# A change to a kernel

A Trainium2 kernel in raw Bass. Each change is traced through the code before it is run; then its result is given, and at the end why.

## The inputs

From the reference program:

~~~python
D_MODEL = 1024
BATCH = 1
SEQ = 512
DEPTH = 1
DEC_BATCH = 8
DEC_SEQ = 4
PAST_LEN = 2048
PAGE_SIZE = 128
D_MIX = D_MODEL
NSA_WIDTH = D_MIX // 2
GM_WIDTH = D_MIX - NSA_WIDTH
HEAD_DIM = 64
N_HEADS = NSA_WIDTH // HEAD_DIM
N_KV = 2
HPG = N_HEADS // N_KV
KV_WIDTH = N_KV * HEAD_DIM
L_BLK = 64
N_SEL = 16
WINDOW = 512
WIN_QBLK = 128
SEL_QBLK = 16
CMP_HIDDEN = 2 * HEAD_DIM
GM_DIM = 64
GM_GROUPS = GM_WIDTH // GM_DIM
CHUNK = 128
N_EGROUPS = 4
EXPERTS_PER_GROUP = 4
N_EXPERTS = N_EGROUPS * EXPERTS_PER_GROUP
TOP_K = 2
EXPERT_HIDDEN = 512
N_PROJ = NSA_WIDTH + 6 * KV_WIDTH + 3 * N_HEADS + 2 * GM_WIDTH
EPS = 1e-6
NEG_INF = -1e30
kernel_name = 'hymba_gmlp_nsa_hmoe_step'
~~~

The reference program's inputs, by name, type and shape:

~~~text
x_prompt: float32 [1, 512, 1024]
x_sample: float32 [8, 4, 1024]
cache_cmp_kv: float32 [1, 160, 128, 2, 2, 64]
cache_sel_kv: float32 [1, 160, 128, 2, 2, 64]
state_win_kv: float32 [1, 8, 512, 2, 2, 64]
page_table: int32 [8, 16]
norm1_g: float32 [1, 1024]
w_in: float32 [1, 1024, 2328]
pe_cmp: float32 [1, 2, 64, 64]
w_cmp1: float32 [1, 2, 4096, 128]
w_cmp2: float32 [1, 2, 128, 64]
gm_ln_g: float32 [1, 8, 64]
gm_ln_b: float32 [1, 8, 64]
w_spatial: float32 [1, 8, 128, 128]
b_spatial: float32 [1, 8, 128]
out_norm_g: float32 [1, 1024]
w_out: float32 [1, 1024, 1024]
norm2_g: float32 [1, 1024]
w_router_group: float32 [1, 1024, 4]
b_router_group: float32 [1, 4]
w_router_expert: float32 [1, 1024, 16]
b_router_expert: float32 [1, 16]
w_gate_e: float32 [1, 16, 1024, 512]
w_up_e: float32 [1, 16, 1024, 512]
w_down_e: float32 [1, 16, 512, 1024]
final_norm_g: float32 [1024]
~~~

## The kernel

This version passes the check below. Parts that the changes do not touch are left out, as marked.

~~~python
from contextlib import ExitStack
import numpy as np
import concourse.bass as bass
from concourse import mybir
F32 = mybir.dt.float32
I32 = mybir.dt.int32
U32 = mybir.dt.uint32
ALU = mybir.AluOpType
ACT = mybir.ActivationFunctionType
AX = mybir.AxisListType.X
P = 128
D = 1024
# ... lines 13 to 17 left out
PT = SEQ // P
TILES = PT + 1
# ... lines 20 to 31 left out
BLK_Q, BLK_KC, BLK_KW, BLK_V, BLK_U = range(5)
# ... lines 33 to 119 left out
    earlier = (i[None, :] < i[:, None]).astype(np.float32).reshape(1, -1)
    return c, alibi, np.repeat(earlier, P, 0)
def hybrid_layer(nc, t, o):
    scratch_h2 = nc.dram_tensor("h2_rows", (TOK, D), F32, kind="Internal").ap()
    scratch_x3 = nc.dram_tensor("x3_rows", (TOK + CAP, D), F32, kind="Internal").ap()
    with ExitStack() as ctx:
# ... lines 126 to 128 left out
        def sem(name):
            if name not in sems:
                sems[name] = ctx.enter_context(nc.semaphore(name))
            return sems[name]
# ... lines 133 to 167 left out
        pb = [ctx.enter_context(nc.psum_tensor(f"pb{i}", [P, 512], F32)) for i in range(8)]
# ... lines 169 to 230 left out
                if ahead is not None:
                    ahead(*unit(*u))
            turn(0, 0, 0)
            first(*unit(0, 0, 0))
            turn(1, 0, 1)
            first(*unit(1, 0, 1))
            turn(2, 1, 0)
            last(*unit(0, 0, 0))
            first(*unit(2, 1, 0))
            turn(3, 1, 1)
            last(*unit(1, 0, 1))
            with eng.Fori(1, E // 2 - 1) as m:
                first(*unit(2 * m + 1, m, 1))
                turn(2 * m + 2, m + 1, 0)
                last(*unit(2 * m, m, 0))
                first(*unit(2 * m + 2, m + 1, 0))
                turn(2 * m + 3, m + 1, 1)
                last(*unit(2 * m + 1, m, 1))
            first(*unit(E - 1, E // 2 - 1, 1))
            last(*unit(E - 2, E // 2 - 1, 0))
            last(*unit(E - 1, E // 2 - 1, 1))
        def rows_of(g):
            return slice(64 * g, 64 * g + 64)
        def page_numbers(eng, first):
            return [eng.value_load(pages[0:1, first + j:first + j + 1], min_val=0, max_val=NPOOL - 1) for j in range(PAGES)]
        def load_pages(eng, numbers, table, dst, name, part=slice(0, 256)):
            for j, page in enumerate(numbers):
                eng.dma_start(dst[:, 256 * j + part.start:256 * j + part.stop],
                              table[bass.ds(page, 1), :, part].rearrange("o p n -> (o p) n")).then_inc(sem(name), 16)
        KEYS, VALUES = slice(0, 128), slice(128, 256)
# ... lines 261 to 269 stand in the diff
                  for h in range(0, HPG, heads_at_once[i])]
        LAST = len(groups) - 1
        AFTER_SCORES = {5: [("turned", 0, 0)], 6: [("turned", 0, 2)], 19: [("turned", 1, 0)], 20: [("turned", 1, 2)]}
        AFTER_ALL = {0: [("selected", 0, 0)], 1: [("selected", 0, 1)], 2: [("selected", 0, 2)], 3: [("selected", 0, 3)],
                     5: [("turned", 0, 1)], 6: [("turned", 0, 3)], 7: [("values", 0, 0)],
                     8: [("small", 1, 0), ("window", 1, 0)], 10: [("importance", 1, 0)], 11: [("window_turned", 1, 0)],
                     14: [("selected", 1, 0)], 15: [("selected", 1, 1)], 16: [("selected", 1, 2)], 17: [("selected", 1, 3)],
                     19: [("turned", 1, 1)], 20: [("turned", 1, 3)], 21: [("values", 1, 0)]}
        units_before = [sum(G * len(hs) for _, _, hs in groups[:s]) for s in range(len(groups) + 1)]
        def pair_ended(s):
            i, br_, hs = groups[s]
            return 2 * i + br_ if hs[-1] == HPG - 1 else None
        block = ctx.enter_context(nc.Block())
        @block.sync
        def _(sp):
            def load(dst, src, name):
                sp.dma_start(dst, src).then_inc(sem(name), 16)
            def w_in(nb):
                a, b = CUT[nb]
                dst = ring[:, WIN_SLOT[nb], WIN_AT[nb]:WIN_AT[nb] + KD * (b - a)].rearrange("p (k n) -> p k n", k=KD)
                load(dst, t["w_in"][:, a:b].rearrange("(k p) n -> p k n", p=P), "ring_in%d" % WIN_SLOT[nb])
            cmp_dst = ring[:, 2:4, :].rearrange("p s n -> p (s n)")
            load(vec[:, 0:KD], t["g1"], "g1_in")
            a, b = CUT[BLK_Q]
            wv = ring[:, WIN_SLOT[BLK_Q], 0:KD * (b - a)].rearrange("p (k n) -> p k n", k=KD)
# ... lines 295 to 300 stand in the diff
            load(pe[:, :, :], t["pe"], "pe_in")
            load(w2[:, :, :], t["w2"], "pe_in")
# ... lines 303 to 309 stand in the diff
            load(tabs[0:NS, 2560:2816], t["ws_s"], "gm_in")
            load(bst, t["bs_t"], "gm_in")
            load(bss, t["bs_s"], "gm_in")
            load(distance, t["alibi"][:, 0:512], "alibi_in")
            sp.wait_ge(sem("proj_done"), TILES)
            w_in(BLK_KW)
            numbers = page_numbers(sp, 32)
            sp.wait_ge(sem("cmp_mm"), 2)
            load_pages(sp, numbers, t["cmp_pages"], cmp_dst, "cmp_in_sp")
            sp.wait_ge(sem("proj_done"), 2 * TILES)
            w_in(BLK_V)
            numbers = page_numbers(sp, 64)
            sp.wait_ge(sem("cmp_mm"), 4)
            load_pages(sp, numbers, t["cmp_pages"], cmp_dst, "cmp_in_sp")
            numbers = page_numbers(sp, 96)
            sp.wait_ge(sem("cmp_mm"), 6)
            load_pages(sp, numbers, t["cmp_pages"], cmp_dst, "cmp_in_sp")
            sp.wait_ge(sem("proj_done"), 4 * TILES)
            w_in(BLK_U)
            def state(hf):
                load(ring[:, STATE_SLOT[hf], :].rearrange("p (q n) -> p q n", q=HALF),
                     t["win"][hf * HALF:(hf + 1) * HALF].rearrange("q p n -> p q n"),
                     "ring_in%d" % STATE_SLOT[hf])
            def selected(hf, part=slice(0, 256), held=None):
                for q in range(0, HALF, 2):
                    load_pages(sp, held[q] if hf else page_numbers(sp, PAGES * q), t["sel_pages"], ring[:, SEL_SLOT[q], :],
                               "sel_in%d" % q, part)
            wo = ring[:, 4:6, :].rearrange("p s n -> p (s n)").rearrange("p (k n) -> p k n", k=KD)
            def w_out(half):
                k = KD // 2 * half
# ... lines 340 to 411 left out
        def _(te):
            def mm(out, lhsT, rhs, start=True, stop=True):
                return nc.tensor.matmul(out, lhsT, rhs, start=start, stop=stop)
            def position_bias():
                te.wait_ge(sem("pacc_ready"), 1)
                te.wait_ge(sem("cst_in"), 16)
                for c in range(2):
                    ins = mm(pb[7][:, 500 + c:501 + c], pacc[:, c, :], ones[:, 0:1])
                ins.then_inc(sem("peb_mm"), 1)
            def compress(s):
                last = s == 3
                te.wait_ge(sem("cmp_in_sp"), 16 * PAGES * (s + 1))
                te.wait_ge(sem("cmp_in_po"), 16 * PAGES * (s + 1))
                if s == 0:
                    te.wait_ge(sem("w1_in"), 16)
                    te.wait_ge(sem("proj_out"), TILES)
                else:
                    te.wait_ge(sem("hc_ready"), 2 * s)
                count = 2 * PAGES
                if last:
                    te.wait_ge(sem("turn_out"), 2 * TILES)
                    count += PT
                raw = ring[:, 2:5, :].rearrange("p s n -> p (s n)")[:, 0:256 * count].rearrange(
                    "p (j c l n) -> p c l j n", j=count, c=2, l=32)
                for c in range(2):
                    for l in range(32):
                        ins = mm(pb[6 + c][:, 0:4 * count], w1[:, c, l, :], raw[:, c, l, :, :], l == 0, l == 31)
                    ins.then_inc(sem("cmp_mm"), 1)
            def compress_last():
                te.wait_ge(sem("hc_ready"), 8)
                te.wait_ge(sem("pcmp_h"), 2)
                hcv = hc.rearrange("p c (j g n) -> p c j g n", g=G, n=2)
                for g in range(G):
                    mm(pb[6][64 * g:64 * g + 64, 0:256], w2[:, 0, :], hcv[:, 0, :, g, :])
                for b in range(NB):
                    for g in range(G):
                        r = 32 * (b // HALF)
                        ins = mm(pb[7][r:r + 32, 128 * (b % HALF) + 64 * g:128 * (b % HALF) + 64 * g + 64],
                                 hc[:, 1, 64 * b + 32 * g:64 * b + 32 * g + 32], w2[:, 1, :])
                ins.then_inc(sem("comp_mm"), 1)
            turn = {BLK_Q: 4, BLK_KC: 3, BLK_KW: 1}
            def lanes(hf):
                return [(slice(32 * q, 32 * q + 32), hf * HALF + q) for q in range(HALF)]
            def project(n):
                nb, i = divmod(n, TILES)
# ... lines 457 to 463 stand in the diff
                if i == PT:
                    cols = (b - a) // 4
                    for k in range(KD):
                        for j in range(4):
                            ins = mm(bank[NS * j:NS * j + NS, 0:cols], xT[:, k, SEQ:TOK],
                                     wv[:, k, cols * j:cols * j + cols], k == 0, k == KD - 1)
                    ins.then_inc(sem("proj_done"), 1)
                    return
                for k in range(KD):
                    ins = mm(bank[:, 0:b - a], xT[:, k, i * P:i * P + P], wv[:, k, :], k == 0, k == KD - 1)
                ins.then_inc(sem("proj_done"), 1)
            def turned(n):
                nb, i = divmod(n, TILES)
                rows = ROWS[i]
                t = n - BLK_Q * TILES
# ... lines 479 to 485 stand in the diff
                    elif nb == BLK_KC:
                        src = stk[0:rows, i % 4, 128 * m:128 * m + 128] if m < 2 else kvn[0:rows, i, 0:128]
                    else:
                        src = kvn[0:rows, i, 256:384]
                    ins = nc.tensor.transpose(bank[:, 128 * m:128 * m + rows], src, ident[0:rows, 0:rows])
                ins.then_inc(sem("turned"), 1)
            def small_scores(hf):
                te.wait_ge(sem("qbd_ready"), 1)
                te.wait_ge(sem("comp_ready"), 2)
                te.wait_ge(sem("proj_out"), 4 * TILES)
                te.wait_ge(sem("gate_ready"), 1)
                after(te, "samp_o", hf)
                out = pb[SMALL]
                for r, b in lanes(hf):
                    mm(out[r, 0:32], qbd[:, b, :], kcs[:, 32 * b:32 * b + 32])
                for r, b in lanes(hf):
                    mm(out[r, 32:64], qbd[:, b, :], kwT[:, SEQ:TOK])
                for r, b in lanes(hf):
                    mm(out[r, 64:96], qbd[:, b, :], ksT[:, SEQ:TOK])
                mm(out[:, 96:120], cst[0:32, C_SG + hf * P:C_SG + (hf + 1) * P], gates[0:32, PT, :]
                   ).then_inc(sem("samp_small"), 1)
            def window_scores(hf):
                te.wait_ge(sem("ring_in%d" % STATE_SLOT[hf]), STATE_LOADS[hf])
                for q, (r, b) in enumerate(lanes(hf)):
                    ins = mm(pb[STREAM][r, :], qbd[:, b, :], ring[:, STATE_SLOT[hf], 1024 * q:1024 * q + 512])
                ins.then_inc(sem("samp_win"), 1)
            def importance(hf):
                te.wait_ge(sem("pc_norm"), hf + 1)
                mm(pb[SMALL][:, 0:32], cst[:, C_HS:C_HS + P], small[:, 96:128])
                te.wait_ge(sem("win_biased"), hf + 1)
# ... lines 516 to 565 left out
            def sampled(piece, hf, m):
# ... lines 567 to 576 left out
                elif piece == "turned":
# ... lines 578 to 633 left out
                if hs[0] == 0:
                    te.wait_ge(sem("pcv_ready"), 4)
                    if pair >= 1:
                        te.wait_ge(sem("oT_ready"), pair)
                n = P * len(hs)
                for m in range(i + 1):
                    for g in range(G):
                        col = 128 + 256 * b + 64 * g
                        ins = mm(pb[6][rows_of(g), P * hs[0]:P * hs[0] + n], kvn[:, m, col:col + 64],
                                 pts[s % 2][:, g, n * m:n * m + n], m == 0, m == i)
                ins.then_inc(sem("pv_mm"), 1)
            def turn_results(pair):
                te.wait_ge(sem("oT_ready"), pair + 1)
                if pair >= 1:
                    te.wait_ge(sem("combined"), pair)
                for h in range(HPG):
                    ins = nc.tensor.transpose(pb[7][:, P * h:P * h + P], oT[:, P * h:P * h + P], ident)
                ins.then_inc(sem("o_turned"), 1)
            wq = ring[:, WIN_SLOT[BLK_Q], 0:KD * W].rearrange("p (k n) -> p k n", k=KD)
            for k in range(KD):
                te.wait_ge(sem("first_in%d" % PIECE_OF[k]), 32)
                te.wait_ge(sem("xg_ready"), k + 1)
                for i in range(PT):
                    ins = mm(pb[i][:, :], xT[:, k, i * P:i * P + P], wq[:, k, :], k == 0, k == KD - 1)
                    if k == KD - 1:
                        ins.then_inc(sem("proj_done"), 1)
            te.wait_ge(sem("ss_ready"), 1)
            for i in range(PT):
                mm(pb[6][:, i:i + 1], sq[0][:, P * i:P * i + P], small[:, 0:1])
            for j in range(4):
# ... lines 664 to 689 stand in the diff
            compress_last()
            te.wait_ge(sem("turn_out"), 3 * TILES)
            te.wait_ge(sem("hrep_ready"), 1)
            for g in range(G):
                mm(pb[4][64 * g:64 * g + 64, 0:PBLK], w2[:, 0, :], hp[:, 0, PBLK * g:PBLK * (g + 1)])
            for half in range(2):
                ins = mm(pb[4][64 * half:64 * half + 64, 64:128], hrep, w2[:, 1, :])
            ins.then_inc(sem("comp_mm"), 1)
            project(4 * TILES + 1)
            small_scores(0)
            compressed_scores(0)
            window_scores(0)
            project(4 * TILES + 2)
            compressed_turned(0)
            importance(0)
            project(4 * TILES + 3)
            compressed_scores(1)
            project(4 * TILES + 4)
            te.wait_ge(sem("proj_out"), 5 * TILES)
            te.wait_ge(sem("gm_ready"), 3)
            te.wait_ge(sem("comp_ready"), 2)
            for g in range(GM):
                mm(pb[(0, 1, 4, 5)[g // 2]][:, 256 * (g % 2):256 * (g % 2) + 256], wst[:, g, :], vn[:, 0:PT, 64 * g:64 * g + 64])
                ins = mm(pb[6][0:NS, 64 * g:64 * g + 64], wss[:, g, :], vn[0:NS, PT, 64 * g:64 * g + 64])
            ins.then_inc(sem("gm_mm"), 1)
            compressed_turned(1)
            window_turned(0)
            compressed_values(0)
            for v in range(LAST + 5):
                if v <= LAST:
# ... lines 720 to 825 left out
            def gate_up(e, n, par, turn):
                te.wait_ge(sem("xt_ready"), 2 * n + 2)
                after(te, "h_ready", n)
                for slots, bank, weights, done in ((WG, 2, "wg_in", "g_mm"), (WU, 3, "wu_in", "u_mm")):
                    te.wait_ge(sem(weights + "%d" % par), 16 * (turn + 1))
                    wv = ring[:, slots[par], :].rearrange("p (k f) -> p k f", k=KD)
                    for f in range(FE):
                        for k in range(KD):
                            ins = mm(pb[bank][:, CAP * f:CAP * f + CAP], wv[:, k, P * f:P * f + P],
# ... lines 835 to 858 left out
        def _(act):
# ... lines 860 to 865 left out
            def compress(s):
                for c in range(2):
                    act.wait_ge(sem("cmp_mm"), 2 * s + c + 1)
                    bank = pb[6 + c]
                    if c == 0:
                        A(hc[:, c, P * s:P * s + P], bank[:, 0:128], ACT.Gelu_apprx_tanh,
                          bias=peb[:, c:c + 1]).then_inc(sem("hc_ready"), 1)
                        continue
                    for b in range(2):
                        at = P * s + 64 * b
                        ins = A(hc[:, c, at:at + 64].rearrange("p (g j n) -> p j g n", g=G, n=2),
                                bank[:, 64 * b:64 * b + 64].rearrange("p (j g n) -> p j g n", g=G, n=2),
                                ACT.Gelu_apprx_tanh, bias=peb[:, c:c + 1])
                    ins.then_inc(sem("hc_ready"), 1)
            def samples_projected(nb, n, bank):
                if nb == BLK_Q:
                    act.wait_ge(sem("turned"), PT - 1)
                elif nb == BLK_KC:
                    act.wait_ge(sem("turned"), TILES + 1)
                    act.wait_ge(sem("kvc_first"), 16)
                for j in range(4):
                    r = slice(NS * j, NS * j + NS)
                    if nb >= BLK_V:
                        ins = A((vn, ug)[nb - BLK_V][0:NS, PT, P * j:P * j + P], bank[r, 0:P], ACT.Gelu_apprx_tanh,
                                scale=rtok[r, PT:TILES])
                    elif nb == BLK_Q:
                        g, h = j // 2, 2 * (j % 2)
                        ins = A(stg[0:NS, n % 2, :].rearrange("p (h g d) -> p g h d", h=HPG, g=G)[:, g, h:h + 2],
                                bank[r, 0:P].rearrange("p (h d) -> p h d", h=2), ACT.Copy, scale=rsq[r, PT:TILES])
                    elif nb == BLK_KC:
                        dst = stk[0:NS, 0, P * j:P * j + P] if j < 2 else kvn[0:NS, PT, P * (j - 2):P * (j - 1)]
                        ins = A(dst, bank[r, 0:P], ACT.Copy, scale=rtok[r, PT:TILES])
                    else:
                        keys = min(70 * j + 70, 256) - 70 * j
                        ins = A(kvn[0:NS, PT, 256 + 70 * j:256 + 70 * j + keys], bank[r, 0:keys], ACT.Copy,
                                scale=rtok[r, PT:TILES])
                        if j == 3:
                            ins = A(gates[0:NS, PT, :], bank[r, keys:70], ACT.Copy, scale=rtok[r, PT:TILES])
                ins.then_inc(sem("proj_out"), 1)
            def projected(n):
                nb, i = divmod(n, TILES)
                rows = ROWS[i]
                act.wait_ge(sem("proj_done"), n + 1)
                bank = bank_of(n)
                if i == PT:
                    samples_projected(nb, n, bank)
                elif nb >= BLK_V:
                    A((vn, ug)[nb - BLK_V][0:rows, i, :], bank[0:rows, :], ACT.Gelu_apprx_tanh, scale=rtok[0:rows, i:i + 1]).then_inc(sem("proj_out"), 1)
                elif nb == BLK_Q:
                    if i >= 2:
                        act.wait_ge(sem("turned"), i - 1)
                    for g in range(G):
                        ins = A(stg[0:rows, n % 2, :].rearrange("p (h g d) -> p g h d", h=HPG, g=G)[:, g],
                                bank[0:rows, :].rearrange("p (g h d) -> p g h d", h=HPG, g=G)[:, g],
                                ACT.Copy, scale=rsq[0:rows, i:i + 1])
                    ins.then_inc(sem("proj_out"), 1)
                elif nb == BLK_KC:
                    if i == 0:
                        act.wait_ge(sem("turned"), TILES)
                    A(stk[0:rows, i % 4, :], bank[0:rows, 0:256], ACT.Copy, scale=rtok[0:rows, i:i + 1])
                    A(kvn[0:rows, i, 0:256], bank[0:rows, 256:512], ACT.Copy, scale=rtok[0:rows, i:i + 1]).then_inc(sem("proj_out"), 1)
                else:
                    A(kvn[0:rows, i, 256:512], bank[0:rows, 0:256], ACT.Copy, scale=rtok[0:rows, i:i + 1])
                    A(gates[0:rows, i, :], bank[0:rows, 256:280], ACT.Copy, scale=rtok[0:rows, i:i + 1]).then_inc(sem("proj_out"), 1)
# ... lines 930 to 954 left out
            def sampled(piece, hf, m):
# ... lines 956 to 965 left out
                elif piece == "turned":
                    selected_turned(hf, m)
            def compressed_exp(c):
                act.wait_ge(sem("pcx_ready"), c + 1)
                A(xc, xc, ACT.Exp, scale=-1.0).then_inc(sem("pce_ready"), 1)
            def compressed_out(c):
                act.wait_ge(sem("pcv_mm"), c + 1)
                for k in range(2):
                    nc.scalar.copy(ov[:, 2 * c + k, :], pb[7 - k][:, :]).then_inc(sem("pcv_ready"), 1)
            def exponentials(s):
                i, b, hs = groups[s]
                n = P * (i + 1)
                pair = 2 * i + b
                if hs[0] == 0 and pair >= 4:
                    act.wait_ge(sem("combined"), pair - 3)
                u = units_before[s]
                for h in hs:
                    for g in range(G):
                        act.wait_ge(sem("biased"), u + 1)
                        v = prob[s % 3][:, g, (h - hs[0]) * n:(h - hs[0]) * n + n]
                        total = 376 + 8 * (pair % 4) + HPG * g + h
                        A(v, v, ACT.Exp, scale=-1.0, bias=rt[:, 160 + u % 32:161 + u % 32],
                          accum_out=rt[:, total:total + 1]).then_inc(sem("probs"), 1)
                        u += 1
            def probs_out(s):
                i, b, hs = groups[s]
                n = P * (i + 1) * len(hs)
                act.wait_ge(sem("pt_mm"), 2 * s + 1)
                if s >= 2:
                    act.wait_ge(sem("pv_mm"), s - 1)
                nc.scalar.copy(pts[s % 2][:, 0, 0:n], pb[4][:, 0:n]).then_inc(sem("pt_out0"), 1)
            def results_out(pair, s):
                act.wait_ge(sem("pv_mm"), s + 1)
# ... lines 999 to 1020 stand in the diff
            compress(3)
            for c in range(2):
                A(hp[:, c, :].rearrange("p (g i b) -> p i g b", g=G, i=PT),
                  pb[6 + c][:, 128:144].rearrange("p (i g b) -> p i g b", g=G, i=PT), ACT.Gelu_apprx_tanh,
                  bias=peb[:, c:c + 1]).then_inc(sem("pcmp_h"), 1)
            projected(4 * TILES)
            act.wait_ge(sem("comp_mm"), 1)
            for n in range(2):
                ins = nc.scalar.copy(kvn[32 + 32 * n:64 + 32 * n, PT, :], pb[7][32 * n:32 * n + 32, :])
            ins.then_inc(sem("comp_ready"), 1)
            projected(4 * TILES + 1)
            compressed_weights(0)
            compressed_exp(0)
            window_weights(0)
            projected(4 * TILES + 2)
            importance(0)
            projected(4 * TILES + 3)
            projected(4 * TILES + 4)
            compressed_exp(1)
            act.wait_ge(sem("gm_done"), 1)
            for i in range(TILES):
                after(act, "mix_sq", i)
                A(ov[0:ROWS[i], i, :], ug[0:ROWS[i], i, :], ACT.Square,
                  accum_out=rt[0:ROWS[i], 362 + i:363 + i]).then_inc(sem("mix_sq"), 1)
            window_turned(0)
            act.wait_ge(sem("mix_sq"), TILES)
            compressed_out(0)
            for v in range(LAST + 4):
                if v == 1:
                    compressed_out(1)
# ... lines 1051 to 1143 left out
        def _(dve):
# ... lines 1145 to 1150 left out
            V.memset(gates[:, :, :], 0.0).then_inc(sem("gates_zero"), 1)
            link(V.memset(qbd[:, :, :], 0.0))
            link(V.memset(rt[:, :], 0.0))
            link(V.memset(small[:, :], 1.0))
            dve.wait_ge(sem("g1_in"), 16)
            for k in range(KD):
                dve.wait_ge(sem("sq_ready"), k + 1)
                V.tensor_scalar(xT[:, k, :], xT[:, k, :], vec[:, k:k + 1], None, ALU.mult).then_inc(sem("xg_ready"), 1)
                if k >= 1:
                    link(V.tensor_tensor(sq[0], sq[0], sq[k], ALU.add))
            dve.sem_inc(sem("ss_ready"), 1)
            dve.wait_ge(sem("rs_mm"), 1)
            link(V.tensor_scalar(rtok, pb[6][:, 0:TILES], 1.0 / D, EPS, ALU.mult, ALU.add))
            V.reciprocal(rtok, rtok).then_inc(sem("recip"), 1)
            dve.wait_ge(sem("rstd"), 1)
            link(V.tensor_scalar(rsq, rtok, -(HD ** -0.5), None, ALU.mult))
            dve.sem_inc(sem("rs_ready"), 1)
            def position_bias():
                dve.wait_ge(sem("pe_in"), 48)
                dve.wait_ge(sem("w1_in"), 16)
                for l in range(32):
                    for c in range(2):
                        if l == 0:
                            ins = V.tensor_scalar(pacc[:, c, :], w1[:, c, l, :], pe[:, c, l:l + 1], None, ALU.mult)
                        else:
                            ins = V.scalar_tensor_tensor(out=pacc[:, c, :], in0=w1[:, c, l, :], scalar=pe[:, c, l:l + 1],
                                                         in1=pacc[:, c, :], op0=ALU.mult, op1=ALU.add)
                    link(ins)
                dve.sem_inc(sem("pacc_ready"), 1)
            def turned(t):
# ... lines 1181 to 1187 stand in the diff
                                          cst[:, C_QF:C_QF + HPG][:, :, None].to_broadcast([P, HPG, rows]), ALU.mult)
                elif nb == BLK_KC:
                    if i < PT:
                        for c in range(2):
                            src = bank[:, 128 * c:128 * c + 128].rearrange("p (b l q) -> p q l b", b=2, q=2)
                            for g in range(G):
                                for q in range(2):
                                    V.tensor_copy(xp[64 * q:64 * q + 64, c, i, :, 2 * g:2 * g + 2],
                                                  src[64 * g:64 * g + 64, q, :, :])
                    ins = V.tensor_copy(ksT[:, i * P:i * P + rows], bank[:, 256:256 + rows])
                else:
                    ins = V.tensor_copy(kwT[:, i * P:i * P + rows], bank[:, 128 * 0:rows])
                ins.then_inc(sem("turn_out"), 1)
                if t == TILES - 1:
                    dve.wait_ge(sem("turn_out"), TILES)
                    for g in range(G):
                        ins = V.tensor_tensor(
                            qbd[64 * g:64 * g + 64, :, 16 * g:16 * g + 16].rearrange("p b (h n) -> p b h n", h=HPG),
                            qT[64 * g:64 * g + 64, :, SEQ:TOK].rearrange("p h (b n) -> p b h n", b=NB),
                            cst[64 * g:64 * g + 64, C_QI:C_QI + HPG][:, None, :, None].to_broadcast([64, NB, HPG, NT]), ALU.mult)
# ... lines 1208 to 1217 stand in the diff
            link(V.tensor_scalar(gall, gall, 1.0, None, ALU.add))
            link(V.reciprocal(gall, gall))
            dve.sem_inc(sem("gate_ready"), 1)
            dve.wait_ge(sem("gm_in"), 96)
            V.tensor_tensor(wst, wst, cst[:, C_TRI:C_TRI + P][:, None, :].to_broadcast([P, GM, P]), ALU.mult
                            ).then_inc(sem("gm_ready"), 1)
            V.tensor_tensor(wss, wss, cst[0:NS, C_WS:C_WS + NS][:, None, :].to_broadcast([NS, GM, NS]), ALU.mult
                            ).then_inc(sem("gm_ready"), 1)
            link(V.memset(lst, 1.0))
            for i in range(TILES):
                rows = ROWS[i]
                dve.wait_ge(sem("proj_out"), BLK_V * TILES + i + 1)
                v = vn[0:rows, i, :].rearrange("p (g d) -> p g d", g=GM)
                mean, var = small[0:rows, 136:144], lst[0:rows, 8 * i:8 * i + 8]
                link(V.tensor_reduce(mean, v, AX, ALU.add))
                link(V.tensor_scalar(mean, mean, 1.0 / HD, None, ALU.mult))
                link(V.tensor_tensor(v, v, mean[:, :, None].to_broadcast([rows, GM, HD]), ALU.subtract))
                s2 = lsq[0:rows, :].rearrange("p (g d) -> p g d", g=GM)
                link(V.tensor_tensor(s2, v, v, ALU.mult))
                link(V.tensor_reduce(var, s2, AX, ALU.add))
            link(V.tensor_scalar(lst, lst, 1.0 / HD, EPS, ALU.mult, ALU.add))
            V.reciprocal(lst, lst).then_inc(sem("recip"), 1)
            dve.wait_ge(sem("rstd"), 2)
            for i in range(TILES):
                rows = ROWS[i]
                v = vn[0:rows, i, :].rearrange("p (g d) -> p g d", g=GM)
                r = lst[0:rows, 8 * i:8 * i + 8]
                link(V.tensor_tensor(v, v, r[:, :, None].to_broadcast([rows, GM, HD]), ALU.mult))
                link(V.tensor_tensor(vn[0:rows, i, :], vn[0:rows, i, :], lng[0:rows, :], ALU.mult))
                link(V.tensor_tensor(vn[0:rows, i, :], vn[0:rows, i, :], lnb[0:rows, :], ALU.add))
# ... lines 1248 to 1619 left out
                    experts(b)
            def mean_square(i):
                dve.wait_ge(sem("x3_sq"), i + 1)
                rs = small[:, 32 + i:33 + i]
                link(V.tensor_scalar(rs, rs, 1.0 / D, EPS, ALU.mult, ALU.add))
                V.reciprocal(rs, rs).then_inc(sem("recip"), 1)
            def last_norm(i):
                rows = ROWS[i]
                dve.wait_ge(sem("rstd"), 4 + TILES + i)
                V.scalar_tensor_tensor(out=x2[0:rows, i, :], in0=x2[0:rows, i, :], scalar=small[0:rows, 32 + i:33 + i],
                                       in1=gf[0:rows, :], op0=ALU.mult, op1=ALU.mult).then_inc(sem("out_ready"), 1)
            dve.wait_ge(sem("gf_in"), 16)
            for i in range(TILES + 1):
                if i < TILES:
                    mean_square(i)
                if i >= 1:
                    last_norm(i - 1)
        @block.gpsimd
        def _(po):
            def store(dst, src, name, n=16):
                po.dma_start(dst, src).then_inc(sem(name), 16)
            nc.gpsimd.iota(ints[:, 20:25], pattern=[[P, TILES]], base=0, channel_multiplier=1).then_inc(sem("iota"), 1)
            cmp_dst = ring[:, 2:4, :].rearrange("p s n -> p (s n)")
            def half_pages(s):
                numbers = page_numbers(po, 32 * s + PAGES)
                after(po, "cmp_mm", 2 * s)
                load_pages(po, numbers, t["cmp_pages"], cmp_dst[:, PAGES * 256:], "cmp_in_po")
            def selected(hf, part=slice(0, 256), held=None):
                for q in (1, 3):
                    load_pages(po, held[q] if hf else page_numbers(po, PAGES * q), t["sel_pages"], ring[:, SEL_SLOT[q], :],
# ... lines 1650 to 1661 stand in the diff
                po.dma_start(dst, kvn[0:rows, i, 0:256]).then_inc(sem("kv_out"), 16)
# ... lines 1663 to 1668 stand in the diff
            po.wait_ge(sem("gm_ready"), 3)
            po.dma_start(o[8], vn[0:NS, PT, :]).then_inc(sem("gmv_out"), 16)
            held = {q: page_numbers(po, PAGES * (HALF + q)) for q in (1, 3)}
            po.wait_ge(sem("sel_mm"), 4)
            selected(1, KEYS, held)
            po.wait_ge(sem("samp_pv"), 1)
            for q in (1, 3):
                po.wait_ge(sem("sel_in%d" % q), 16 * 2 * PAGES)
            selected(1, VALUES, held)
            po.wait_ge(sem("attn_done"), 1)
            nc.gpsimd.iota(slot_row_i, pattern=[[1, CAP]], base=1, channel_multiplier=0).then_inc(sem("iota"), 1)
            for i in range(TILES):
                rows = ROWS[i]
                po.wait_ge(sem("h2_ready"), i + 1)
                po.dma_start(scratch_h2[i * P:i * P + rows, :], h2[i % 2][0:rows, :]
                             ).then_inc(sem("h2_out%d" % (i % 2)), 16)
                po.dma_start(scratch_x3[i * P:i * P + rows, :], x2[0:rows, i, :]).then_inc(sem("x2_out"), 16)
            po.wait_ge(sem("mix_used"), TILES)
            for k in range(2):
                nc.gpsimd.memset(xe[k], 0.0).then_inc(sem("xe_zero"), 1)
            for k in range(2):
                po.wait_ge(sem("h2_out%d" % k), 16 * (3 - k))
            po.wait_ge(sem("xe_zero"), 2)
            po.dma_start(scratch_x3[TOK:TOK + CAP, :], xe[0][0:CAP, :]).then_inc(sem("x2_out"), 16)
            po.wait_ge(sem("slots_ready"), 1)
            last_token = po.to_reg(TOK - 1)
            def gathered(n):
                after(po, "xt_mm", n - 1)
                po.indirect_dma_start(xe[n % 2][0:CAP, :], None, scratch_h2,
                                      bass.IndirectOffsetOnAxis(slot_tokens[0:CAP, n:n + 1].bitcast(U32), 0),
# ... lines 1699 to 1730 left out
def _layouts(inp):
# ... lines 1732 to 1734 left out
    consts, alibi, earlier = constants()
# ... lines 1736 to 1740 left out
    return {
# ... lines 1742 to 1756 left out
        "w_in": a("w_in")[0], "w_out": a("w_out")[0],
# ... lines 1758 to 1782 left out
~~~

## The check

Each version is built for the chip and then run in the instruction-level simulator with its race detector on. The run must end, and the outputs must be finite and agree with the reference within bounds. A version can fail by a data race, a semaphore race, a deadlock, NaN or inf, wrong values, a read of memory that it has not written, or a refusal by the build. The simulator fills memory that was never written with NaN and refuses most reads of bytes that still belong to an earlier tile.

## Change 1, to the kernel above

~~~diff
--- before.py
+++ after.py
@@ -261,9 +261,11 @@
         PIECES = ((0, 1), (1, 2), (2, 4), (4, 6), (6, 8))
         PIECE_OF = (0, 1, 2, 2, 3, 3, 4, 4)
         def bank_of(n):
-            if n == PT:
-                return pb[7]
+            if n in (PT, TILES):
+                return pb[7 if n == PT else 4]
             return pb[(0, 1, 4, 5)[n % 4] if n // TILES == BLK_U else n % 4]
+        def turn_bank(t):
+            return pb[5 + t % 2 if t < TILES else 4 + t % 2]
         SMALL, STREAM = 3, 2
         heads_at_once = (4, 2, 1, 1)
         groups = [(i, br_, range(h, h + heads_at_once[i])) for i in range(PT) for br_ in range(2)
@@ -295,6 +297,7 @@
             for n, (k, end) in enumerate(PIECES):
                 load(xr[:, k * TOK:end * TOK], t["xT"][:, k * TOK:end * TOK], "first_in%d" % n)
                 load(wv[:, k:end, :], t["w_in"][k * P:end * P, a:b].rearrange("(k p) n -> p k n", p=P), "first_in%d" % n)
+            w_in(BLK_KC)
             load(pages[:, :], t["pages"], "pages_in")
             load(cst[:, :], t["consts"], "cst_in")
             load(vec[:, KD:2 * KD], t["gout"], "pe_in")
@@ -303,7 +306,6 @@
             load(ring[:, 0:2, :], t["w1"], "w1_in")
             sp.wait_ge(sem("pages_in"), 16)
             load_pages(sp, page_numbers(sp, 0), t["cmp_pages"], cmp_dst, "cmp_in_sp")
-            w_in(BLK_KC)
             load(lng, t["ln_g"].to_broadcast([P, 512]), "gm_in")
             load(lnb, t["ln_b"].to_broadcast([P, 512]), "gm_in")
             load(tabs[:, 1024:2048], t["ws_t"], "gm_in")
@@ -457,7 +459,7 @@
                 a, b = CUT[nb]
                 if i == 0 and nb != BLK_Q:
                     te.wait_ge(sem("ring_in%d" % WIN_SLOT[nb]), WIN_LOADS[nb])
-                if n > PT:
+                if n > TILES:
                     te.wait_ge(sem("proj_out"), n - 3)
                 bank = bank_of(n)
                 wv = ring[:, WIN_SLOT[nb], WIN_AT[nb]:WIN_AT[nb] + KD * (b - a)].rearrange("p (k n) -> p k n", k=KD)
@@ -479,7 +481,7 @@
                 te.wait_ge(sem("proj_out"), n + 1)
                 if t >= 2:
                     te.wait_ge(sem("turn_out"), t - 1)
-                bank = pb[4 + t % 2]
+                bank = turn_bank(t)
                 for m in range(turn[nb]):
                     if nb == BLK_Q:
                         src = stg[0:rows, n % 2, 128 * m:128 * m + 128]
@@ -664,26 +666,33 @@
                 ins = mm(pb[6][NS * j:NS * j + NS, PT:TILES], sq[0][:, SEQ:TOK], small[:, 0:1])
             ins.then_inc(sem("rs_mm"), 1)
             project(PT)
+            project(TILES)
             te.wait_ge(sem("cst_in"), 16)
-            for n in range(TILES):
+            turned(0)
+            turned(1)
+            project(TILES + 1)
+            turned(2)
+            turned(3)
+            project(TILES + 2)
+            turned(4)
+            for n in range(TILES + 3, 2 * TILES):
+                turned(n - 3)
+                project(n)
+            for n in range(2 * TILES - 3, 2 * TILES):
                 turned(n)
-            te.wait_ge(sem("rs_ready"), 1)
             compress(0)
-            for n in range(TILES, 2 * TILES):
-                project(n)
-                if n == TILES + 1:
-                    position_bias()
-                if n > TILES:
-                    turned(n - 1)
-            turned(2 * TILES - 1)
-            compress(1)
             for n in range(2 * TILES, 3 * TILES):
                 project(n)
+                if n == 2 * TILES + 1:
+                    position_bias()
                 if n > 2 * TILES:
                     turned(n - 1)
             turned(3 * TILES - 1)
+            compress(1)
+            for n in range(3 * TILES, 3 * TILES + 2):
+                project(n)
             compress(2)
-            for n in range(3 * TILES, 4 * TILES):
+            for n in range(3 * TILES + 2, 4 * TILES):
                 project(n)
             compress(3)
             project(4 * TILES)
@@ -999,22 +1008,24 @@
                 after(act, "combined", pair)
                 nc.scalar.copy(oT, pb[6][:, :]).then_inc(sem("oT_ready"), 1)
             act.wait_ge(sem("rs_ready"), 1)
-            for n in range(TILES + 2):
+            for n in range(2 * TILES):
+                projected(n)
+            act.wait_ge(sem("gates_zero"), 1)
+            for n in range(2 * TILES, 2 * TILES + 2):
                 projected(n)
             act.wait_ge(sem("peb_mm"), 1)
             nc.scalar.copy(peb[:, :], pb[7][:, 500:502]).then_inc(sem("peb_ready"), 1)
             act.wait_ge(sem("peb_ready"), 1)
             compress(0)
-            for n in range(TILES + 2, 2 * TILES):
-                projected(n)
-            compress(1)
-            act.wait_ge(sem("gates_zero"), 1)
-            for n in range(2 * TILES, 3 * TILES):
+            for n in range(2 * TILES + 2, 3 * TILES):
                 projected(n)
             act.wait_ge(sem("proj_out"), 3 * TILES)
             A(gates[:, :, :], gates[:, :, :], ACT.Exp, scale=-1.0).then_inc(sem("gate_exp"), 1)
+            compress(1)
+            for n in range(3 * TILES, 3 * TILES + 2):
+                projected(n)
             compress(2)
-            for n in range(3 * TILES, 4 * TILES):
+            for n in range(3 * TILES + 2, 4 * TILES):
                 projected(n)
             act.wait_ge(sem("recip"), 2)
             A(lst, lst, ACT.Sqrt).then_inc(sem("rstd"), 1)
@@ -1181,7 +1192,7 @@
                 nb, i = divmod(t + BLK_Q * TILES, TILES)
                 rows = ROWS[i]
                 dve.wait_ge(sem("turned"), t + 1)
-                bank = pb[4 + t % 2]
+                bank = turn_bank(t)
                 if nb == BLK_Q:
                     ins = V.tensor_tensor(qT[:, :, i * P:i * P + rows],
                                           bank[:, :].rearrange("p (h n) -> p h n", h=HPG)[:, :, 0:rows],
@@ -1208,10 +1219,10 @@
                         link(ins)
                     dve.sem_inc(sem("qbd_ready"), 1)
             dve.wait_ge(sem("cst_in"), 16)
-            for t in range(TILES):
+            for t in range(2 * TILES):
                 turned(t)
             position_bias()
-            for t in range(TILES, 3 * TILES):
+            for t in range(2 * TILES, 3 * TILES):
                 turned(t)
             dve.wait_ge(sem("gate_exp"), 1)
             gall = gates[:, :, :].rearrange("p i n -> p (i n)")
@@ -1650,12 +1661,11 @@
                                "sel_in%d" % q, part)
             po.wait_ge(sem("pages_in"), 16)
             half_pages(0)
-            half_pages(1)
             for i in range(TILES):
                 po.wait_ge(sem("proj_out"), BLK_KC * TILES + i + 1)
                 dst = o[2][i * P:i * P + P] if i < PT else o[3]
                 po.dma_start(dst, stk[0:ROWS[i], i % 4, :]).then_inc(sem("kvc_first" if i == 0 else "kvc_out"), 16)
-            half_pages(2)
+            half_pages(1)
             for i in range(TILES):
                 rows = ROWS[i]
                 dst = o[4][i * P:i * P + P] if i < PT else o[5]
@@ -1663,6 +1673,7 @@
                 po.wait_ge(sem("proj_out"), BLK_KW * TILES + i + 1)
                 dst = o[6][i * P:i * P + P] if i < PT else o[7]
                 po.dma_start(dst, kvn[0:rows, i, 256:512]).then_inc(sem("kv_out"), 16)
+            half_pages(2)
             half_pages(3)
             po.wait_ge(sem("cmp_mm"), 8)
             selected(0)
~~~

### Trace

1. The diff in order.
 - `bank_of`: tile 5 moves from pb1 to pb4.
 - `turn_bank`: the transposes' bank is pb5/pb6 for t < 5, and 4 + t % 2 from t = 5.
 - sync: `w_in(BLK_KC)` is issued earlier, before w1 and the compression pages (ring, ring_in semaphore).
 - `project`: the proj_out wait begins at n = 6 instead of n = 5.
 - TensorE `turned`: uses `turn_bank`.
 - TensorE main order: project(5) comes before the first transposes, `compress(0)` after tile 9, `position_bias` after project(11), `compress(1)` after block KW, `compress(2)` after project(16). The explicit rs_ready wait goes.
 - ScalarE order follows the same plan.
 - VectorE `turned` uses `turn_bank`; its `position_bias` moves behind t = 9.
 - gpsimd: `half_pages(1)` follows the KC stores and `half_pages(2)` follows the KW stores.

2. Projection banks. With TILES = 5 and PT = 4, n = 0..3 use pb0..pb3, n = 4 uses pb7, n = 5 uses pb4, n = 6 pb2, n = 7 pb3, n = 8 pb0, n = 9 pb1. project(5) has no proj_out wait; is pb4 free? No printed earlier instruction of the start uses pb4, as rs_mm went to pb6. project(6) waits proj_out >= 3, which covers tile 2 in pb2; project(7) waits 4 for tile 3; project(8) waits 5 and project(9) waits 6, for tiles 0 and 1. A middle trip, n = 12 in pb0, waits 9, which covers tile 8. These hold.

3. rs_mm and pb6. turned(1) writes pb6, where VectorE reads `pb6[:, 0:TILES]` for rtok. Could the transpose overtake that read? turned(1) waits `proj_out >= 2`, ScalarE's projected tiles follow `act.wait_ge(sem("rs_ready"), 1)`, and VectorE posts rs_ready after the linked chain through rtok. The removed explicit wait is therefore covered.

4. Transpose banks by hand, from `pb[5 + t % 2 if t < TILES else 4 + t % 2]`:
 - t = 0: pb5; t = 1: pb6; t = 2: pb5; t = 3: pb6; t = 4: pb5.
 - t = 5: 4 + 1 = pb5; t = 6: pb4; t = 7: pb5; t = 8: pb4; t = 14: pb4.
 The guard is `if t >= 2: te.wait_ge(sem("turn_out"), t - 1)`. It covers evacuations 0 to t - 2. That is enough only if t and t - 1 use different banks. At the boundary, t = 4 and t = 5 both use pb5.

5. Does anything else order turned(5) behind VectorE's read of t = 4? TensorE runs `turned(4)`, then the loop with n = 8 calls `turned(5)` at once. Its waits are proj_out >= 6 and turn_out >= 4. turn_out = 4 means t = 0..3 were evacuated. VectorE's t = 4 posts the fifth increment, which is not awaited. Could proj_out >= 6 imply it? ScalarE's projected(5) has `if i == 0: act.wait_ge(sem("turned"), TILES)`, which is TensorE's fifth transpose completion, not VectorE's read. It then makes two copies, into stk and kvn, and posts proj_out. The earlier projected calls wait on proj_done and on turned up to 3; rs_ready is long past. No edge leads from VectorE's fifth read to ScalarE or to TensorE.

6. Do the footprints meet? For t = 4, rows = 32 and VectorE reads `bank[:, :].rearrange("p (h n) -> p h n", h=HPG)[:, :, 0:rows]`: columns 0:32, 128:160, 256:288 and 384:416 on 128 partitions. turned(5) has turn[BLK_KC] = 3 and rows = 128, so it writes columns 0:384 on all partitions. The bytes overlap, and the bank and all quadrants are common. The Trainium skill's PSUM page says a TensorE write and a VectorE access to the same bank and quadrant at once raise a collision, and asks for a semaphore guard. No such guard covers this pair.

7. The next boundaries. t = 6 in pb4: the earlier user is project(5), read by projected(5), and turned(6) waits proj_out >= 7, so it closes. t = 7 in pb5 waits turn_out >= 6, which covers t = 5. The last, t = 14, waits 13, covering t = 12 in pb4. Only 4 to 5 is short.

8. compress(0) in pb6 and pb7. The last transpose in pb6 is t = 3; turned(5) already waited turn_out >= 4. For pb7, compress(0) waits proj_out >= 5, so tile 4 is read. Later `position_bias` writes pb7 columns 500:502. Compress's accumulation is finished by then, so clearing bits loses no sum, and ScalarE reads peb after peb_mm, before its compress reads. VectorE posts pacc_ready after t = 9, whose transposes TensorE issued before compress(0). This holds.

9. Deadlock at the start. projected(2) needs turned >= 1: turned(0) needs only proj_out >= 1. project(6) needs proj_out >= 3, then turned(2) runs and projected(4) gets its turned >= 3. turned(4) needs proj_out >= 5, and projected(5) needs turned >= 5; both follow. projected(9) needs turned >= 6 and kvc_first, whose store needs proj_out 6. The chain advances.

10. Pages and weights. Sync loads the second half set at cmp_mm >= 2, after compress(0). gpsimd issues half_pages(1) after proj_out 10, with its own cmp_mm wait of 2. half_pages(2) needs cmp_mm 4, and comes after stores that need proj_out 15, which ScalarE reaches before its compress(1). Sync's w_in(BLK_V) needs proj_done 10 and cmp_mm 2, both before V's projections. WIN_SLOT's values are left out; KC has no printed conflict with w1 in slots 0:2 or pages in 2:4, and its load was already issued without a slot-release wait.

11. Weighing. The reordering advances without a cycle, and pb4, pb6 and pb7 are guarded. The unordered pair is TensorE's turned(5) write and VectorE's t = 4 read, both in pb5. It is missing on every schedule as a dependency edge, whatever the timing, so a race detector is expected to report it early. Wrong values in qT's sample columns would be a consequence only if the timing falls badly. The forecast is a data race.

Verdict before the run: it fails with a data race (chance of passing: 4 in 100).

### Result

The version failed with a data race.

~~~text
PsumBankConflict: PSUM bank conflict (core 0): PE WRITE(pb5) and the earlier DVE READ(pb5) both use PSUM bank 5, partitions 0-31, and nothing orders them: the earlier instruction is DVE instruction #27 and engine PE is only synchronized with DVE instructions through #26.
Prior Instruction I-6922 : DVE TensorTensor wait:S[turned]>=5 out=[dt.float32@qT_set+512:[[2176, 128], [544, 4], [1, 32]]] in=[dt.float32@pb5_set:[[512, 128], [128, 4], [1, 32]], dt.float32@cst_set+1906:[[2562, 128], [1, 4], [0, 32]]] op=AluOpType.mult  update:S[turn_out]++1
Current Instruction I-2416 :  PE Matmult wait:S[turn_out]>=4 out=[dt.float32@pb5_set:[[512, 128], [1, 128]]] in=[dt.float32@cst_set:[[2562, 128], [1, 128]], dt.float32@work_set+2048:[[3072, 128], [1, 128]]] start_tensor_calc=True stop_tensor_calc=True is_transpose=True tile_size=(128, 128) tile_position=(0, 0) 
~~~

## Trying a fix

Steps 4 to 6 found it: I-2416 is turned(5) writing pb5 after turn_out>=4, and I-6922 is VectorE's t = 4 read, which posts the fifth increment. The new turn_bank repeats pb5 at the boundary. The repair must make neighbouring transposes alternate banks there too.

~~~diff
--- before.py
+++ after.py
@@ -266,5 +266,5 @@
             return pb[(0, 1, 4, 5)[n % 4] if n // TILES == BLK_U else n % 4]
         def turn_bank(t):
-            return pb[5 + t % 2 if t < TILES else 4 + t % 2]
+            return pb[5 + t % 2 if t < TILES else 5 - t % 2]
         SMALL, STREAM = 3, 2
         heads_at_once = (4, 2, 1, 1)
~~~

From t = 5 the banks run pb4, pb5, pb4. turned(5) waits proj_out >= 6, past the read of project(5) in pb4; turned(6) waits turn_out >= 5, past t = 4 in pb5. t = 14 now ends in pb5, and turn_out >= 3 * TILES precedes the later pb4 and pb5 writes. No wait is added, so no new cycle. The remaining risk is a second fault in the moved loads or in left-out buffer overlaps such as pacc. Chance of passing: 84 in 100.

The patched version passed the check.

The pass confirms that the swapped order cures the fault in the simulator; the patched version was not run on a chip. It adds no wait and keeps the whole reordering. One claim is too strong: "must make neighbouring transposes alternate banks". The guard in TensorE's `turned` could be mended instead, with a wait for `turn_out` of t at t = TILES; that would hold this transpose behind VectorE's previous read.

## Why change 1 failed

The rule comes from the code: `te.wait_ge(sem("turn_out"), t - 1)` leaves the immediately preceding evacuation unawaited, so by itself it is enough only if consecutive transposes use different banks. Before the change, `pb[4 + t % 2]` alternated throughout and kept it true.

A chip is exposed too. The Trainium skill's PSUM page says simultaneous accesses by TensorE and VectorE to one bank and quadrant raise `PSUM_COLLISION` and can spoil data. Whether the two would overlap in time there is not run.

The trace in hindsight. Steps 4 to 6 decided it and hold: the repeated bank, the absence of an indirect order through ScalarE, and the overlapping columns. Step 10 partly rested on left-out lines, the values of `WIN_SLOT`; the pass of the patched version, which keeps the load order, shows no fault there under the simulator. That pass also bears out step 9's answer on deadlock in the simulator, and no second fault showed behind the first.

To carry over. When a bank rotation switches formula partway, list the banks on both sides of the switch and compare them with how many evacuations the reuse wait covers. A wait of t - 1 leaves the immediately preceding transpose unguarded if its bank repeats and no other wait orders its evacuation first.
